# A change to a kernel

A Trainium2 kernel in raw Bass. Each change is traced through the code before it is run; then its result is given, and at the end why.

## The inputs

From the reference program:

~~~python
D_MODEL = 1024
BATCH = 1
SEQ = 1024
DEPTH = 1
HEAD_DIM = 64
FOX_HEADS = 8
FOX_WIDTH = FOX_HEADS * HEAD_DIM
MLSTM_HEADS = 8
MLSTM_QK_DIM = 32
MLSTM_V_DIM = 64
MLSTM_QK_WIDTH = MLSTM_HEADS * MLSTM_QK_DIM
MLSTM_V_WIDTH = MLSTM_HEADS * MLSTM_V_DIM
MIX_WIDTH = FOX_WIDTH + MLSTM_V_WIDTH
CONV_WIDTH = 4
FOX_BLOCK = 128
MLSTM_CHUNK = 64
SPLIT_WIDTHS = (FOX_WIDTH, FOX_WIDTH, FOX_WIDTH, FOX_HEADS,
                MLSTM_QK_WIDTH, MLSTM_QK_WIDTH, MLSTM_V_WIDTH,
                MLSTM_HEADS, MLSTM_HEADS, MLSTM_V_WIDTH)
IN_PROJ_WIDTH = sum(SPLIT_WIDTHS)
N_EXPERTS = 32
TOP_K = 4
D_EXPERT = D_MODEL
SWIGLU_ALPHA = 1.702
SWIGLU_LIMIT = 7.0
MOE_BLOCK = 128
NORM_EPS = 1e-5
kernel_name = "hymba_fox_mlstm_moe_layer"
_drawn_inputs = setup_inputs
def setup_inputs(seed: int = 0) -> dict:
    key = jax.random.key(seed)
    ks = jax.random.split(key, 20)
    n = jax.random.normal
    L = DEPTH
    return {
        "x": n(ks[0], (BATCH, SEQ, D_MODEL), jnp.float32),
        "attn_norm_w": 1.0 + 0.02 * n(ks[1], (L, D_MODEL), jnp.float32),
        "w_in": n(ks[2], (L, D_MODEL, IN_PROJ_WIDTH), jnp.float32) * D_MODEL ** -0.5,
        "fox_f_bias": 3.0 + 0.5 * n(ks[3], (L, FOX_HEADS), jnp.float32),
        "fox_q_norm_w": 1.0 + 0.02 * n(ks[4], (L, HEAD_DIM), jnp.float32),
        "fox_k_norm_w": 1.0 + 0.02 * n(ks[5], (L, HEAD_DIM), jnp.float32),
        "fox_out_norm_w": 1.0 + 0.02 * n(ks[6], (L, FOX_WIDTH), jnp.float32),
        "mlstm_conv_w": 0.5 * n(ks[7], (L, CONV_WIDTH, 2 * MLSTM_QK_WIDTH), jnp.float32),
        "mlstm_i_bias": 0.1 * n(ks[8], (L, MLSTM_HEADS), jnp.float32),
        "mlstm_f_bias": 3.0 + 0.5 * n(ks[9], (L, MLSTM_HEADS), jnp.float32),
        "mlstm_out_norm_w": 1.0 + 0.02 * n(ks[10], (L, MLSTM_V_WIDTH), jnp.float32),
        "w_out": n(ks[11], (L, MIX_WIDTH, D_MODEL), jnp.float32) * MIX_WIDTH ** -0.5,
        "moe_norm_w": 1.0 + 0.02 * n(ks[12], (L, D_MODEL), jnp.float32),
        "router_w": n(ks[13], (L, D_MODEL, N_EXPERTS), jnp.float32) * D_MODEL ** -0.5,
        "router_b": 0.01 * n(ks[14], (L, N_EXPERTS), jnp.float32),
        "expert_w_gate_up": n(ks[15], (L, N_EXPERTS, D_MODEL, 2 * D_EXPERT), jnp.float32) * D_MODEL ** -0.5,
        "expert_b_gate_up": 0.01 * n(ks[16], (L, N_EXPERTS, 2 * D_EXPERT), jnp.float32),
        "expert_w_down": n(ks[17], (L, N_EXPERTS, D_EXPERT, D_MODEL), jnp.float32) * D_EXPERT ** -0.5,
        "expert_b_down": 0.01 * n(ks[18], (L, N_EXPERTS, D_MODEL), jnp.float32),
    }
def setup_inputs(seed=0):
    import zlib
    import numpy as np
    out = dict(_drawn_inputs(seed))
    spreads = {}
    factors = {'mlstm_i_bias': 8.0, 'expert_b_gate_up': 8.0, 'expert_b_down': 8.0}
    for name, (base, spread) in spreads.items():
        noise = np.random.default_rng([zlib.crc32(name.encode()), seed]).standard_normal(out[name].shape)
        drawn = base * np.exp(spread * noise) if base else spread * noise
        out[name] = __import__('jax').numpy.asarray(drawn.astype(out[name].dtype))
    for name, factor in factors.items():
        out[name] = (out[name] * factor).astype(out[name].dtype)
    return out
~~~

## The kernel

This version passes the check below. Parts that the changes do not touch are left out, as marked.

~~~python
import math
import concourse.bass as bass
from concourse import mybir
P = 128
D = 1024
S = 1024
TT = S // P
KT = D // P
H = 8
HD = 64
QK = 32
AUG = HD + 2
SC = 2 * HD
VA = HD + 1
NE = 32
TOPK = 4
CH = 512
# ... lines 18 to 22 left out
UN = 64
NW = 3 * UN
SBMAX = S * TOPK // UN + NE
SLOTS = (SBMAX + 2) * UN
SSB = S * TOPK // NW + NE
NCH = 6
GU = 4
HC = CH // 2
C_FQ, C_FK, C_FV, C_FF, C_MQ, C_MV, C_MI, C_MF, C_MO = 0, 512, 1024, 1536, 1544, 2056, 2568, 2576, 2584
def layer_kernel(nc, A, out):
# ... lines 33 to 41 left out
    class Region:
        def __init__(self, at, size):
            self.at, self.end = at, at + size
        def take(self, name, shape, dt=f32):
# ... lines 46 to 48 left out
            t = nc.alloc_sbuf_tensor_at(name, shape, dt, offset=self.at)
            self.at += (n + 63) // 64 * 64
            assert self.at <= self.end, name
# ... lines 52 to 68 left out
    A_CONST = ext.at
    ones = ext.take("ones", [P, P])
    before = ext.take("before", [P, P])
# ... lines 72 to 77 left out
    A_TR = ext.at
    TR = ext.take("TR", [P, TT, P])
    E0 = ext.at
# ... lines 81 to 105 left out
    R = r1c.take("R", [P, S])
# ... lines 107 to 148 left out
    dY = dram("dY", [SLOTS, D])
# ... lines 150 to 228 left out
    def stage12():
# ... lines 230 to 262 left out
        with nc.Block() as block:
            @block.sync
            def _(sp):
# ... lines 266 to 289 left out
                def piece(t, s):
# ... lines 291 to 307 left out
                    elif t < TT:
# ... lines 309 to 779 left out
            def _(pe):
# ... lines 781 to 840 left out
                def piece(t, s):
# ... lines 842 to 851 left out
                    elif t < TT:
# ... lines 853 to 906 left out
    hots = Region(r3e.at, 4 * KB).take("hots", [P, H, P])
# ... lines 908 to 979 left out
    idxall = ext.take("idxall", [P, SBMAX + 2, 2], u32)
    tab = ext.take("tab", [1, SSB + 1, 3], i32)
# ... lines 982 to 985 left out
    E1 = ext.at
# ... lines 987 to 992 left out
    NUM = SBMAX + 4
# ... lines 994 to 997 left out
    iotaR = r5.take("iotaR", [P, UN])
# ... lines 999 to 1023 left out
    oneR = r5w.take("oneR", [P, 2, TOPK, UN])
    tokR = r5w.take("tokR", [P, 2, TOPK, UN], f32r)
# ... lines 1026 to 1041 left out
    r6e = Region(ext.at, 16 * KB)
    yb = r6e.take("yb", [P, 2, CH])
    yl = r6e.take("yl", [P, 2, CH])
    xg = r6e.take("xg", [P, 2, D])
    btT = Region(ext.at + 16 * KB, 2 * KB).take("btT", [P, 2, 2 * GU, NE])
    r6f = Region(ext.at + 16 * KB + 2304, nc.sbuf_usable_end - ext.at - 16 * KB - 2304)
# ... lines 1048 to 1050 left out
    sg = r6t.take("sg", [P, GU * NW])
    icur = r6f.take("icur", [P, 2], u32)
    bcur = r6f.take("bcur", [P, 2, 2 * GU])
# ... lines 1054 to 1061 left out
    def load_half(sp, c, e, hf):
        for g in range(2):
            ks = slice(hf * HK + 2 * g, hf * HK + 2 * g + 2)
            if c < GU:
                at = (c % 2) * D + (c // 2) * CH
                src = w_gu[bass.ds(e, 1), :, ks, at:at + CH]
            else:
                src = w_dn[bass.ds(e, 1), :, ks, (c - GU) * CH:(c - GU + 1) * CH]
# ... lines 1070 to 1084 left out
    def height(h):
        return P if h == 0 else UN
    def gather(pool, h):
        if h == 0:
            pool.indirect_dma_start(xg[:, 0], None, dH2, bass.IndirectOffsetOnAxis(ap=icur[:, 0:1], axis=0)).then_inc(s_xg[0], 16)
        else:
            pool.indirect_dma_start(xg[:, 1, 0:CH], None, dH2half, bass.IndirectOffsetOnAxis(ap=icur[:, 1:2], axis=0)).then_inc(s_xg[1], 16)
    HI, LO = (slice(0, P), slice(P, NW)), (slice(NW + UN, 2 * NW), slice(NW, NW + UN))
# ... lines 1093 to 1112 left out
    def stage3():
# ... lines 1114 to 1126 left out
        s_wb, s_rw, s_xr, s_st = s4("wb"), s4("rw"), [s4("x0"), s4("x1")], [s4("st0"), s4("st1")]
# ... lines 1128 to 1139 left out
        def on_sync(sp):
# ... lines 1141 to 1162 left out
            for b in range(S * TOPK // P, SLOTS // P):
                if b == S * TOPK // P:
                    sp.wait_ge(s_zero, 1)
                sp.dma_start(dY[b * P:(b + 1) * P, :].rearrange("p (a c) -> p a c", a=4), bc(zeros[:].unsqueeze(1), [P, 4, 2 * P])).then_inc(s_filled, 16)
# ... lines 1167 to 1178 left out
            for t in range(TT + 1):
# ... lines 1180 to 1191 left out
                if t >= 1:
                    sp.wait_ge(s_x1, 2 * t)
                    sp.dma_start(dX1[tok(t - 1), :], x1[:, (t - 1) % 2]).then_inc(s_st[(t - 1) % 2], 16)
# ... lines 1195 to 1200 left out
            for i in range(2):
                sp.wait_ge(s_st[i], 16 * HT)
                sp.wait_ge(s_sh[i], 16 * HT)
        def on_gpsimd(pool):
# ... lines 1205 to 1208 left out
            for at in (MROW, MROW + H):
                link(pool.affine_select(out=hots[:], in_=hots[:], compare_op=ALU.not_equal, fill=1.0,
                                        base=-at, pattern=[[-1, H], [0, P]], channel_multiplier=1))
# ... lines 1212 to 1253 left out
            pool.iota(iotaR[:], pattern=[[1, UN]], base=0, channel_multiplier=0, allow_small_or_imprecise_dtypes=True)
# ... lines 1255 to 1275 left out
            for i in range(2):
                pool.wait_ge(s_st[i], 16 * HT)
# ... lines 1278 to 1290 left out
        def on_scalar(act):
# ... lines 1292 to 1402 left out
            act.activation(idxall[0:UN, :, 0], ps[7][0:UN, 0:SBMAX + 2], ACT.Copy).then_inc(s_ix, 1)
            act.activation(idxall[UN:P, :, 0], ps[7][0:UN, 1:SBMAX + 3], ACT.Copy).then_inc(s_ix, 1)
            act.activation(idxall[0:UN, :, 1], ps[7][0:UN, 2:SBMAX + 4], ACT.Copy, scale=2.0).then_inc(s_ix, 1)
            act.activation(idxall[UN:P, :, 1], ps[7][0:UN, 2:SBMAX + 4], ACT.Identity, scale=2.0, bias=onec[0:UN, 0:1]).then_inc(s_ix, 1)
# ... lines 1407 to 1410 left out
        def on_vector(dve):
# ... lines 1412 to 1491 left out
            def residual(t, c):
# ... lines 1493 to 1495 left out
                if c == 0 and t >= 2:
                    dve.wait_ge(s_st[t % 2], 16 * (t // 2))
# ... lines 1498 to 1519 left out
            for t in range(TT):
# ... lines 1521 to 1528 left out
                if t in (3, 4):
                    dve.wait_ge(s_bt, 2)
                    at = 32 if t == 3 else 96
                    rows = slice(at, at + NE)
# ... lines 1533 to 1547 left out
            link(dve.tensor_scalar(nb[:], totals, 1.0 / UN, (UN - 1.0) / (2 * UN), ALU.mult, ALU.add))
# ... lines 1549 to 1552 left out
            link(dve.scalar_tensor_tensor(out=rank[:], in0=bc(bs[:].unsqueeze(1), [P, TT, NE]), scalar=float(UN), in1=ps[6][:, 0:TT * NE].rearrange("p (t e) -> p t e", e=NE), op0=ALU.mult, op1=ALU.add))
            link(dve.tensor_tensor(prod[:].rearrange("p (t k) e -> p t k e", k=TOPK), sel[:].rearrange("p (t k) e -> p t k e", k=TOPK), bc(rank[:].unsqueeze(2), [P, TT, TOPK, NE]), ALU.mult))
            link(dve.tensor_reduce(posf[:], prod[:], X, ALU.add))
            link(dve.tensor_scalar(posu[:], posf[:], 1.0 / UN, -(UN - 1.0) / (2 * UN), ALU.mult, ALU.add))
            link(dve.tensor_scalar(posu[:], posu[:], MAGIC, None, ALU.add))
            link(dve.tensor_scalar(posu[:], posu[:], -MAGIC, None, ALU.add))
            link(dve.scalar_tensor_tensor(out=posr[:], in0=posu[:], scalar=-float(UN), in1=posf[:], op0=ALU.mult, op1=ALU.add))
            for t in range(TT):
# ... lines 1561 to 1563 left out
                dve.tensor_tensor(oneR[:, t % 2], bc(iotaR[:].unsqueeze(1), [P, TOPK, UN]), bc(posr[:, ks].unsqueeze(2), [P, TOPK, UN]), ALU.is_equal).then_inc(s_one_r, 1)
# ... lines 1565 to 1586 left out
            dve.tensor_scalar(entf[:, 1:2], entf[:, 1:2], float(SBMAX - 1), None, ALU.min).then_inc(s_tab, 1)
# ... lines 1588 to 1593 left out
            dve.tensor_copy(tab[:].rearrange("a s j -> a j s"), ps[3][0:1, 0:3 * UN].rearrange("a (j s) -> a j s", j=3)[:, :, 0:SSB + 1]).then_inc(s_blocks, 1)
# ... lines 1595 to 1598 left out
        def on_tensor(pe):
# ... lines 1600 to 1616 left out
            def maxima_of_group(g):
# ... lines 1618 to 1621 left out
                for b in range(2):
# ... lines 1623 to 1625 left out
                    for i in range(per):
# ... lines 1627 to 1629 left out
                        for at, to in (((0, t * P), (t * P, w)) if t else ((0, w),)):
                            last = pe.matmul(o[:, i * w + at:i * w + to], QA[0:MROW, 0, head, tok(t)], KA[0:MROW, head, at:to], start=False, stop=i == per - 1 and to == w)
# ... lines 1632 to 1774 left out
            router(TT - 1)
            pe.wait_ge(s_bt, 1)
            for g in range(2):
                for i in range(2 * GU):
                    a, j = i // 4, i % 4
                    rows, at = slice(64 * a, 64 * a + NE), g * CH + j * P
                    last = pe.transpose(ps[a][:, (4 * g + i % 4) * NE:(4 * g + i % 4 + 1) * NE], braw[rows, at:at + P], ident[rows, rows])
            last.then_inc(s_bT, 1)
            pe.wait_ge(s_on, 1)
            for t in range(TT - 1):
                later_tiles(t)
            pe.matmul(ps[6][:, 0:NE], beforeR[:], selS[:, 0], start=False, stop=False)
            pe.matmul(ps[6][:, NE:(TT - 1) * NE], beforeR[:], selS[:, 1:TT - 1].rearrange("p t e -> p (t e)"), start=False, stop=False)
            later_tiles(TT - 1)
            pe.matmul(ps[6][:, (TT - 1) * NE:TT * NE], beforeR[:], selS[:, TT - 1], start=False, stop=True).then_inc(s_rank, 1)
            for t in range(TT):
                pe.wait_ge(s_tok_r, t + 1)
                pe.wait_ge(s_one_u, t + 1)
                for k in range(TOPK):
                    last = pe.matmul(ps[7][0:UN, 0:NUM], tokR[:, t % 2, k], oneU[:, t % 2, k], start=t == 0 and k == 0, stop=t == TT - 1 and k == TOPK - 1)
                last.then_inc(s_list, 1)
            pe.wait_ge(s_diag, 1)
            pe.matmul(ps[2][:, 0:SSB + 1], ones[:], diag[:], start=True, stop=True).then_inc(s_exp, 1)
            pe.wait_ge(s_tab, 1)
            for j in range(3):
                last = pe.matmul(ps[3][0:1, j * UN:j * UN + SSB + 1], entf[:, j:j + 1], ident[:, 0:SSB + 1], start=True, stop=True)
            last.then_inc(s_tb, 1)
            pe.wait_ge(s_ix, 4)
            for h in range(2):
                pe.wait_ge(s_xg[h], 16)
                tokens(pe, h)
        return on_sync, on_gpsimd, on_scalar, on_vector, on_tensor
    YR = 4
    r7 = Region(A_X, 128 * KB)
    yk = r7.take("yk", [P, YR, TOPK, D])
    acc = r7.take("acc", [P, TT, D])
    G3 = r7.take("G3", [P, TT, 3 * NE], f32r)
    GT = r7.take("GT", [P, S], f32r)
    bdr = r7.take("bdr", [P, D])
    bd3 = r7.take("bd3", [P, D], f32r)
    gdiag = r7.take("gdiag", [P, TT, P])
    def stage6():
        def s6(n):
            return sem("s6_" + n)
        s_mm, s_ea, s_up = s6("mm"), s6("evict_act"), s6("up")
        s_waited = s6("waited")
        held.extend([s_xT, s_xhi, s_x, s_blocks])
        s_a, s_aT, s_ahi, s_act = s6("a"), s6("aT"), s6("ahi"), s6("act")
        s_sg, s_clip = s6("sg"), s6("clip")
        s_ecur, s_hot, s_bcur, s_bu = s6("expert_now"), s6("hot"), s6("bias_now"), s6("bias_used")
        s_st, s_y0, s_warm = [s6("st0"), s6("st1")], s6("y0"), s6("warm")
        held.extend([*s_raw[0], *s_raw[1], *s_raw[2], s_hi, s_w, s_ic, *s_xg])
        s_yl = s6("left_rows")
        G2, N2, GN, N4 = 2 * GU, 2 * NCH, 4 * GU, 4 * NCH
        def s7(n):
            return sem("s7_" + n)
        s_x1, s_picked, s_sum, s_sent = [s7("x0"), s7("x1")], [[s7(f"y{i}{k}") for k in range(TOPK)] for i in range(YR)], s7("acc"), s7("out")
        s_gd = s7("gates_diagonal")
        s_bd, s_bhi, s_blo, s_g3, s_gT, s_gt, s_yb, s_xb = s7("bias"), s7("bias_hi"), s7("bias_lo"), s7("gates3"), s7("gates_turned"), s7("gates_kept"), s7("y_bias"), s7("x_bias")
        HI_ALL, LEFT = slice(0, NW), slice(P, 2 * P)
        yfold = lo2[0:UN]
        def pick(n):
            return n // 8, n % 8 // 4, n % 4
        def superblocks(eng, narrow, wide):
            eng.wait_ge(s_blocks, 2)
            n = eng.value_load(nblk[0:1, 0:1], min_val=1, max_val=SSB)
            with eng.Fori(0, SSB) as s:
                with eng.If(s < n):
                    two = eng.value_load(tab[0:1, bass.ds(s, 1), 2:3], min_val=0, max_val=1)
                    with eng.If(two > 0):
                        wide(s)
                    with eng.Else():
                        narrow(s)
                with eng.Else():
                    eng.nop()
            return n
        def on_sync(sp):
            def wait(s_, value):
                sp.wait_ge(s_, value)
                sp.sem_inc(s_waited, 1)
# ... lines 1855 to 1886 stand in the diff
            load(sp, 4, 0)
            sp.wait_ge(s_w, 5)
            load_half(sp, 5, 0, 0)
            sp.wait_ge(s_y0, 1)
            for j in range(2):
                sp.dma_start(dY[0:P, j * CH:(j + 1) * CH], yb[:, j]).then_inc(s_st[j], 16)
            n = superblocks(sp, narrow, wide)
            for t in range(TT):
                sp.wait_ge(s_xb, t + 1)
                sp.dma_start(out2[tok(t), :], acc[:, t]).then_inc(s_sent, 16)
            sp.wait_ge(s_sent, 16 * TT)
            for i in range(3):
                for hf in range(2):
                    wait(s_raw[i][hf], n * 64 + (64 if i < 2 or hf == 0 else 32))
        def on_gpsimd(pool):
            def wait(s_, value):
                pool.wait_ge(s_, value)
                pool.sem_inc(s_waited, 1)
            def columns(e):
                pool.tensor_copy(bcur[:], btT[:, :, :, bass.ds(e, 1)].rearrange("p g i a -> p g (i a)")).then_inc(s_bcur, 1)
            def biases(at, e, count):
                columns(e)
                pool.tensor_copy(ecur[:], expert[:, at]).then_inc(s_ecur, 1)
                wait(s_ecur, count)
                pool.tensor_scalar(hot_e[:], bc(rowkey[:].unsqueeze(2), [P, 2, P]), ecur[:, 0:1], None, ALU.is_equal).then_inc(s_hot, 1)
            def begin(s):
                fb = pool.value_load(tab[0:1, bass.ds(s + 1, 1), 1:2], min_val=0, max_val=SBMAX - 1)
                en = pool.value_load(tab[0:1, bass.ds(s + 1, 1), 0:1], min_val=0, max_val=NE - 1)
                wait(s_xT, s * 2 + 2)
                wait(s_xg[1], s * 16 + 16)
                pool.tensor_copy(icur[:], idxall[:, bass.ds(fb, 1)].rearrange("p u a -> p (u a)")).then_inc(s_ic, 1)
                wait(s_ic, s + 2)
                for h in range(2):
                    gather(pool, h)
                return en
            def narrow(s):
                en = begin(s)
                wait(s_bu, s + 1)
                biases(bass.ds(s + 1, 1), en, s + 2)
            def wide(s):
                en = begin(s)
                for i in range(G2):
                    at = (i % 2) * HC
                    wait(s_up, s * GN + (8 * (i // 4) + 4 + i % 4 + 1))
                    wait(s_a, s * G2 + (2 + max(0, i - 1)))
                    pool.tensor_scalar(u1[:, at:at + NW], zz[:, i % 2], LIMIT + 1.0, 1.0 - LIMIT, ALU.min, ALU.max).then_inc(s_clip, 1)
                wait(s_bu, s + 1)
                biases(bass.ds(s + 1, 1), en, s + 2)
            pool.sem_inc(s_hot, 1)
            pool.sem_inc(s_ecur, 1)
            columns(0)
            n = superblocks(pool, narrow, wide)
            wait(s_xg[0], n * 16 + 16)
            wait(s_xg[1], n * 16 + 16)
            def residual(t):
                pool.dma_start(acc[:, t], dX1[tok(t), :]).then_inc(s_x1[t % 2], 16)
            wait(s_hi, n * N2 + 6)
            wait(s_w, n * N2 + 5)
            for g in range(3):
                pool.dma_start(bdr[NE * g:NE * g + NE], b_dn).then_inc(s_bd, 16)
            residual(0)
            residual(1)
            for i in range(2):
                wait(s_st[i], n * 32 + 16)
            for t in range(TT):
                if t >= YR:
                    pool.wait_ge(s_sum, (TOPK - 1) * (t - YR + 1))
                    pool.wait_ge(s_yb, t - YR + 1)
                for k in range(TOPK):
                    pool.indirect_dma_start(yk[:, t % YR, k], None, dY, bass.IndirectOffsetOnAxis(ap=pos[:, t * TOPK + k:t * TOPK + k + 1], axis=0)).then_inc(s_picked[t % YR][k], 16)
                if t + 2 < TT:
                    pool.wait_ge(s_x1[t % 2], 16 * (t // 2 + 1))
                    residual(t + 2)
        def on_scalar(act):
            def act_hi(s, a):
                act.wait_ge(s_aT, s * G2 + (a + 1) * 4)
                act.activation(A2[:, 4 * a:4 * a + 4, HI[0]], ps[4 + a].rearrange("p (k c) -> p k c", k=4), ACT.Copy, scale=1.0 / ALPHA).then_inc(s_ahi, 4)
            def block_hi(s, i):
                act.wait_ge(s_a, s * G2 + (2 + i + 1))
                act.activation(A2[:, i, HI_ALL], qa[:, (i % 2) * HC:(i % 2) * HC + NW], ACT.Copy, scale=1.0 / ALPHA).then_inc(s_ahi, 1)
            def begin(s):
                act.wait_ge(s_warm, s + 1)
                act.activation(warm[:], onec[:], ACT.Silu).then_inc(s_warm, 1)
            def round_half(s, c, hf):
                if hf == 0:
                    act.wait_ge(s_mm, s * N4 + (4 * c + 4))
                act.wait_ge(s_raw[c % 3][hf], s * 64 + 32 * ((c + 3) // 3 + 1))
                split_hi(act, c % 3, hf)
            def round_next(s, c, late=None):
                round_half(s, c, 0)
# ... lines 1977 to 1984 stand in the diff
                        tokens_hi(act, c - GU, s * 2 + (c - GU + 3))
                    act.wait_ge(s_mm, s * N4 + (4 * c + 4))
                    if c < GU and c % 2 == 0:
                        act.wait_ge(s_a, s * G2 + (2 + 2 * c))
                        act.activation(sg[:, 0:CH], ps[0], ACT.Silu, scale=ALPHA).then_inc(s_ea, 8)
                    if c >= GU:
                        act.wait_ge(s_st[c % 2], s * 32 + 16)
                        act.activation(yb[:, c % 2], ps[2 * (c % 2)], ACT.Copy).then_inc(s_ea, 4)
                    if c == 2:
# ... lines 1994 to 1999 stand in the diff
                a, g, j = pick(n)
                if g == 1:
                    block_hi(s, 4 * a + j)
                    return
                act.wait_ge(s_up, s * GN + (n + 1))
# ... lines 2005 to 2010 stand in the diff
                    a, g, j = pick(n)
                    i, at = 4 * a + j, (n % 2) * NW
                    act.wait_ge(s_mm, s * N4 + (n + 1))
                    if n >= 2:
                        act.wait_ge(s_up, s * GN + (n - 1))
                    act.activation(lo2[:, at:at + NW], ps[n % 4][:, NW:2 * NW], ACT.Identity, bias=bcur[:, g, i:i + 1]).then_inc(s_ea, 1)
                    if n >= 1:
                        passed_on(s, n - 1)
                    if j == 1 and n > 4:
                        round_half(s, n // 4 - 1, 1)
                    if j == 3 and n < GN - 1:
                        round_half(s, n // 4, 0)
                passed_on(s, GN - 1)
                round_next(s, GU - 1)
                for c in range(GU, NCH):
                    tokens_hi(act, c - GU, s * 2 + (c - GU + 3))
                    act.wait_ge(s_mm, s * N4 + (4 * c + 2))
                    act.wait_ge(s_st[c % 2], s * 32 + 16)
                    act.activation(yb[:, c % 2], ps[2 * (c % 2)], ACT.Copy).then_inc(s_ea, 2)
# ... lines 2030 to 2036 stand in the diff
            act.wait_ge(s_w, n * N2 + 5)
            for t in range(TT):
                act.activation(gdiag[:, t], ident[:], ACT.Copy, scale=g4[:, t, 0:1]).then_inc(s_gd, 1)
            act.wait_ge(s_bd, 48)
            act.activation(bd3[0:3 * NE], bdr[0:3 * NE], ACT.Copy).then_inc(s_bhi, 1)
            act.wait_ge(s_gT, 1)
            act.activation(GT[0:3 * NE], pair(3, S)[0:3 * NE], ACT.Copy).then_inc(s_gt, 1)
        def on_vector(dve):
            def act_lo(s, a):
                dve.wait_ge(s_ahi, s * G2 + (a + 1) * 4)
                dve.scalar_tensor_tensor(out=A2[:, 4 * a:4 * a + 4, LO[0]], in0=ps[4 + a].rearrange("p (k c) -> p k c", k=4), scalar=1.0 / ALPHA,
                                         in1=A2[:, 4 * a:4 * a + 4, HI[0]].bitcast(f32), op0=ALU.mult, op1=ALU.subtract).then_inc(s_act, 4)
            def block_lo(s, i):
                dve.wait_ge(s_ahi, s * G2 + (i + 1))
                for h in range(2):
                    last = dve.scalar_tensor_tensor(out=A2[:, i, LO[h]], in0=qa[:, (i % 2) * HC:(i % 2) * HC + NW][:, HI[h]], scalar=1.0 / ALPHA,
                                                    in1=A2[:, i, HI[h]].bitcast(f32), op0=ALU.mult, op1=ALU.subtract)
                last.then_inc(s_act, 1)
            def second_half(s, c):
                split_lo(dve, (c + 2) % 3, 1, s * N2 + (2 * (c + 2) + 2))
            def first_half(s, c):
                split_lo(dve, c % 3, 0, s * N2 + (2 * (c + 3) + 1))
            def narrow(s):
                dve.sem_inc(s_clip, G2)
                dve.wait_ge(s_yl, s * 2 + 2)
                dve.sem_inc(s_yl, 2)
                for c in range(NCH):
                    if c >= GU:
                        tokens_lo(dve, c - GU, s * 2 + (c - GU + 3))
                    if c == GU - 1:
                        act_lo(s, 0)
                    if c < GU and c % 2 == 1:
                        dve.wait_ge(s_mm, s * N4 + (4 * c + 4))
                        dve.wait_ge(s_a, s * G2 + (2 * c))
                        dve.tensor_scalar(u1[:], ps[2], LIMIT + 1.0, 1.0 - LIMIT, ALU.min, ALU.max).then_inc(s_up, 8)
                        dve.wait_ge(s_up, s * GN + (4 * c + 4))
                        dve.wait_ge(s_ea, s * N4 + (4 * c + 12))
                        dve.scalar_tensor_tensor(out=qa[:], in0=sg[:, 0:CH], scalar=TOP, in1=u1[:], op0=ALU.min, op1=ALU.mult).then_inc(s_a, 4)
                    second_half(s, c)
                    if c == GU - 1:
                        act_lo(s, 1)
                    first_half(s, c)
            def wide(s):
                for n in range(GN):
                    a, g, j = pick(n)
                    i, at = 4 * a + j, (n % 2) * NW
                    dve.wait_ge(s_ea, s * N4 + (n + 9))
                    if n >= 2 and pick(n - 2)[1] == 0:
                        dve.wait_ge(s_sg, s * G2 + (4 * pick(n - 2)[0] + pick(n - 2)[2] + 1))
                    dve.tensor_tensor(zz[:, n % 2, HI[0]], ps[n % 4][:, HI[0]], lo2[:, at + UN:at + NW], ALU.add)
                    dve.tensor_tensor(zz[:, n % 2, HI[1]], ps[n % 4][:, HI[1]], lo2[:, at:at + UN], ALU.add).then_inc(s_up, 1)
                    if n == 8:
                        block_lo(s, 3)
                    if g == 1:
                        if j >= 1:
                            block_lo(s, i - 1)
                        dve.wait_ge(s_clip, s * G2 + (i + 1))
                        dve.wait_ge(s_sg, s * G2 + (i + 1))
                        dve.scalar_tensor_tensor(out=qa[:, (i % 2) * HC:(i % 2) * HC + NW], in0=sg[:, j * NW:(j + 1) * NW], scalar=TOP, in1=u1[:, (i % 2) * HC:(i % 2) * HC + NW], op0=ALU.min, op1=ALU.mult).then_inc(s_a, 1)
                    if j == 0 and n >= 4:
                        first_half(s, n // 4 - 1)
                    if j == 2 and n < GN - 4:
                        second_half(s, n // 4)
                block_lo(s, G2 - 1)
                second_half(s, GU - 1)
                first_half(s, GU - 1)
                for c in range(GU, NCH):
                    tokens_lo(dve, c - GU, s * 2 + (c - GU + 3))
                    second_half(s, c)
                    dve.wait_ge(s_ea, s * N4 + (4 * c + 12))
                    dve.wait_ge(s_st[c % 2], s * 32 + 16)
                    dve.tensor_tensor(yl[0:UN, c % 2], ps[2 * (c % 2) + 1][0:UN], yfold, ALU.add).then_inc(s_yl, 1)
                    first_half(s, c)
            dve.sem_inc(s_a, 2)
            dve.sem_inc(s_ea, 8)
            dve.sem_inc(s_act, 2)
            dve.sem_inc(s_yl, 2)
            split_lo(dve, 1, 0, 3)
            split_lo(dve, 1, 1, 4)
            split_lo(dve, 2, 0, 5)
            dve.memset(yb[:], 0.0).then_inc(s_y0, 1)
# ... lines 2118 to 2135 left out
        def on_tensor(pe):
# ... lines 2137 to 2141 left out
            def product(s, o, c, left, ks):
                for k in ks:
                    if k % HK == 0:
                        pe.wait_ge(s_w, s * N2 + (2 * c + 1 + k // HK))
                    last = mm3(pe, o, left[:, k, HI[0]], left[:, k, LO[0]], VH[:, c % 3, k], VL[:, c % 3, k], c >= GU and k == 0, k == KT - 1)
# ... lines 2147 to 2160 left out
            def begin(s):
                pe.wait_ge(s_x, s * 2 + 2)
                pe.wait_ge(s_hot, s + 1)
            def narrow(s):
                begin(s)
                for c in range(NCH):
                    if c == NCH - 1:
                        next_tokens(1, s)
                    pe.wait_ge(s_ea, s * N4 + (4 * c + 4))
                    if c in (GU - 1, NCH - 1):
                        pe.wait_ge(s_up, s * GN + 4 * (c - 1))
                    o = ps[2 * (c % 2)]
                    if c < GU:
                        biased = bias_in(o, c)
                        if c == GU - 1:
# ... lines 2176 to 2179 left out
                    elif c == GU:
# ... lines 2181 to 2189 left out
            def wide(s):
                begin(s)
                for n in range(GN):
                    a, g, j = pick(n)
                    c, o = n // 4, ps[n % 4]
                    if n in (0, 2):
                        pe.wait_ge(s_ea, s * N4 + (2 * n + 4))
                        pe.wait_ge(s_yl, s * 2 + (n // 2 + 1))
# ... lines 2198 to 2212 left out
                for c in range(GU, NCH):
                    next_tokens(c - GU, s)
                    pe.wait_ge(s_up, s * GN + (2 * (c - GU) + 14))
                    o = ps[2 * (c % 2)]
                    if c == GU:
# ... lines 2218 to 2289 left out
~~~

## The check

Each version is built for the chip and then run in the instruction-level simulator with its race detector on. The run must end, and the outputs must be finite and agree with the reference within bounds. A version can fail by a data race, a semaphore race, a deadlock, NaN or inf, wrong values, a read of memory that it has not written, or a refusal by the build. The simulator fills memory that was never written with NaN and refuses most reads of bytes that still belong to an earlier tile. The race detector takes semaphore waits and drains, with what follows from them, as order. Queue order serves between TensorE's matmuls and transposes, except in the row-tile case below; on another engine it does not order a compute instruction's write after an earlier compute instruction's read, whatever the distance. It also counts as data races, when nothing orders them, two engines on one PSUM bank and 32-partition quadrant, reads included; two matmuls from different row tiles of one tiling mode into one bank and quadrant; and two Pool instructions in which different Q7 cores both read or both write the same 16 partitions, the cores being counted from each operand's start partition. A wait on an engine's compute instruction covers its earlier compute instructions. Most reads of SBUF or PSUM bytes last written under another tensor's name are refused, padding included.

## Change 1, to the kernel above

~~~diff
--- before.py
+++ after.py
@@ -1855,32 +1855,19 @@
             def begin(s):
                 e = sp.value_load(tab[0:1, bass.ds(s, 1), 0:1], min_val=0, max_val=NE - 1)
                 en = sp.value_load(tab[0:1, bass.ds(s + 1, 1), 0:1], min_val=0, max_val=NE - 1)
-                fb = sp.value_load(tab[0:1, bass.ds(s, 1), 1:2], min_val=0, max_val=SBMAX - 1)
-                return e, en, fb
+                return e, en
             def narrow(s):
-                e, en, fb = begin(s)
+                e, en = begin(s)
                 for c in range(NCH):
                     wait(s_w, s * N2 + (2 * (c + 2) + 2))
                     load_half(sp, (c + 5) % NCH, e if c == 0 else en, 1)
-                    if c >= GU:
-                        wait(s_ea, s * N4 + (4 * c + 12))
-                        for q in range(2):
-                            at = (c - GU) * CH + q * HC
-                            sp.dma_start(dY[bass.ds(fb * UN, P), at:at + HC], yb[:, c % 2, q * HC:(q + 1) * HC]).then_inc(s_st[c % 2], 16)
                     wait(s_w, s * N2 + (2 * (c + 3) + 1))
                     load_half(sp, c, en, 0)
             def wide(s):
-                e, en, fb = begin(s)
+                e, en = begin(s)
                 for c in range(NCH):
                     wait(s_w, s * N2 + (2 * (c + 2) + 2))
                     load_half(sp, (c + 5) % NCH, e if c == 0 else en, 1)
-                    if c >= GU:
-                        for h in range(2):
-                            if h == 0:
-                                wait(s_ea, s * N4 + (4 * c + 10))
-                            else:
-                                wait(s_yl, s * 2 + (c - GU + 3))
-                            sp.dma_start(dY[bass.ds(fb * UN + h * P, height(h)), (c - GU) * CH:(c - GU + 1) * CH], (yb[:, c % 2], yl[0:UN, c % 2])[h]).then_inc(s_st[c % 2], 16)
                     wait(s_w, s * N2 + (2 * (c + 3) + 1))
                     load_half(sp, c, en, 0)
             sp.wait_ge(s_w, 4)
@@ -1977,8 +1964,19 @@
                 if late is not None:
                     late()
                 round_half(s, c, 1)
+            def first_row(s):
+                return act.value_load(tab[0:1, bass.ds(s, 1), 1:2], min_val=0, max_val=SBMAX - 1)
+            def send(fb, s, c):
+                act.wait_ge(s_ea, s * N4 + (4 * c + 12))
+                for q in range(2):
+                    at = (c - GU) * CH + q * HC
+                    act.dma_start(dY[bass.ds(fb * UN, P), at:at + HC], yb[:, c % 2, q * HC:(q + 1) * HC]).then_inc(s_st[c % 2], 16)
+            def send_left(fb, s, c):
+                act.wait_ge(s_yl, s * 2 + (c - GU + 3))
+                act.dma_start(dY[bass.ds(fb * UN + P, UN), (c - GU) * CH:(c - GU + 1) * CH], yl[0:UN, c % 2]).then_inc(s_st[c % 2], 16)
             def narrow(s):
                 begin(s)
+                fb = first_row(s)
                 act.sem_inc(s_sg, G2)
                 for c in range(NCH):
                     if c >= GU:
@@ -1994,6 +1992,8 @@
                         act_hi(s, 0)
                     if c == GU - 1:
                         round_next(s, c, lambda: act_hi(s, 1))
+                    elif c >= GU:
+                        round_next(s, c, lambda: send(fb, s, c))
                     else:
                         round_next(s, c)
             def passed_on(s, n):
@@ -2005,6 +2005,7 @@
                 act.activation(sg[:, j * NW:(j + 1) * NW], zz[:, n % 2], ACT.Silu, scale=ALPHA).then_inc(s_sg, 1)
             def wide(s):
                 begin(s)
+                fb = first_row(s)
                 act.wait_ge(s_bcur, s + 1)
                 act.wait_ge(s_yl, s * 2 + 2)
                 for n in range(GN):
@@ -2030,7 +2031,11 @@
                     act.wait_ge(s_mm, s * N4 + (4 * c + 4))
                     act.wait_ge(s_yl, s * 2 + (c - GU + 2))
                     act.activation(yfold, ps[2 * (c % 2) + 1][UN:2 * UN], ACT.Copy).then_inc(s_ea, 2)
-                    round_next(s, c)
+                    round_half(s, c, 0)
+                    act.wait_ge(s_ea, s * N4 + (4 * c + 10))
+                    act.dma_start(dY[bass.ds(fb * UN, P), (c - GU) * CH:(c - GU + 1) * CH], yb[:, c % 2]).then_inc(s_st[c % 2], 16)
+                    send_left(fb, s, c)
+                    round_half(s, c, 1)
             act.activation(warm[:], onec[:], ACT.Silu).then_inc(s_warm, 1)
             n = superblocks(act, narrow, wide)
             act.wait_ge(s_hi, n * N2 + 6)
~~~

### Trace

1. Hunks in order.
 - `on_sync.begin`: drops the `fb` load from `tab` and returns `e, en`.
 - SP `narrow`: drops `wait(s_ea, ...4*c+12)` and two `dY` stores from `yb` that increment `s_st[c % 2]`.
 - SP `wide`: drops the waits on `s_ea` (4c+10) and `s_yl`, and the stores of `yb` and `yl`.
 - ACT: adds `first_row` (a `tab` load), `send` and `send_left`; `narrow` loads `fb`.
 - ACT `narrow`: for c = 4 and 5, `send` runs between the two rounded halves.
 - ACT `wide`: loads `fb`; after `yfold` it runs round_half 0, a wait on `s_ea`, the `yb` store, `send_left`, then round_half 1.

2. New operands. `tab` is written by `dve.tensor_copy(tab...)` with `s_blocks`. ACT reaches `first_row` only inside `superblocks`, after `eng.wait_ge(s_blocks, 2)`, and it already loads column 2 of the same row there. Column 1 is inside `[1, SSB + 1, 3]`. The largest row touched is (SBMAX-1)*64 + 128 + 64 = (SBMAX+2)*64 = SLOTS, so the left store ends exactly at the end of `dY`. The DMA page of the Trainium skill puts DMAs from ACT on the hardware generator, and these are plain fp32 SBUF to DRAM copies with no cast or accumulate. The operands are legal.

3. Does `send` wait for the right `yb` in `narrow`? `s_ea` starts at 8 from `dve.sem_inc(s_ea, 8)`. Block 0: the sg activation at c=0 adds 8 (16), c=2 adds 8 (24), c=4 adds 4 (28), c=5 adds 4 (32). The wait is 4*4+12 = 28 at c=4 and 32 at c=5. The block total is 24 = N4, so for s=7 the c=4 value is 168+28 = 196, again that activation's own increment. The increment sits on the activation, so the DMA reads finished bytes. Both are met without another engine.

4. The same in `wide`. Sixteen `lo2` activations take 8 to 24. At c=4 the `yb` copy adds 2 (26) and `yfold` adds 2 (28). The wait before the `yb` store is 4*4+10 = 26, reached at the `yb` copy. At c=5: 30 and 32, wait 30. Could 26 be met without the `yb` copy, because DVE's 8 come at another time? Without those 8, ACT's increments through `yfold` make 20, below 26; with them, ACT's increments come in order. No other increment can meet it.

5. `s_st` counts. SP's initial `sp.dma_start(dY[0:P, ...], yb[:, j])` gives 16 each. `narrow` adds 2*16 from q = 0, 1; `wide` adds 16 (`yb`) and 16 (`yl`). So s_st[i] is 16+32n after n blocks, and Pool waits `n * 32 + 16`. Now SP and ACT both increment it: is that a semaphore race? ACT's first store on s_st[c%2] in block 0 follows its own `act.wait_ge(s_st[c % 2], s * 32 + 16)`, which is 16, so SP's increment is already complete. In later blocks the wait is for the full sum, which needs both stores of the previous block. No wait asks for an intermediate value that either of two stores in flight could supply. DVE's wait for s*32+16 may run after ACT's new store has begun to increment, but that level had already been reached before ACT wrote `yb`. It closes.

6. Reuse of the buffers. `yb[:, 0]` is rewritten in block s+1 at c=4 after s_st[0] >= 32(s+1)+16, i.e. both stores of block s have landed. `yl[0:UN, 0]` is rewritten by DVE after `dve.wait_ge(s_st[c % 2], s * 32 + 16)`. `yb[:, 1]` and `yl[:, 1]` follow s_st[1]. Issue order on ACT's queue is not used anywhere.

7. Overlapping rows of `dY`. A narrow block writes 128 rows from fb*64 and the next block may start at the second 64. The later store must land last. Block s+1's c=4 store follows ACT's s_st[0] wait before the `yb` write, which covers block s's columns 0:512; s_st[1] covers 512:1024. The left store follows DVE's `s_yl`, whose writer waited on the same semaphore. The order holds in DRAM too.
 Zero fill in stage 3 went out on SP, as did the initial zero of rows 0:128. Where `s_filled` is waited is left out. Any SP wait for it ahead of stage 6's initial stores reaches ACT: SP issues the initial store after it, that store's completion gives the 16, and ACT waits for 16. The removed SP lines hold no `s_filled` wait.

8. Can `send_left` deadlock ACT against DVE? In `wide` at c=4 ACT waits s_yl >= 2s+3. DVE before that increment needs: `tokens_lo(..., 2s+3)`, matching ACT's `tokens_hi` earlier at c=4; `second_half(s, 4)` with count 2*6+2 = 14; `s_ea` 28, ACT's `yfold`; `s_st`. Which rounded half is 14? The drain `s_hi, n * N2 + 6` says six halves precede the loop. round_half(s,0,0) is the 7th, so round_half(s,c,hf) is 2c+7+hf, and 14 is round_half(s,3,1), done by `round_next(s, GU - 1)`. DVE's `first_half(s, 3)` needs 13, also done.
 At c=5: `first_half(s, 4)` needs 15 = round_half(s,4,0), before the send; `second_half(s, 5)` needs 16 = round_half(s,4,1), after send_left(4) but before send_left(5). yl(4) needs neither 15 nor 16. In the earlier wide part, halves 8, 10 and 12 come at n = 5, 9, 13, ahead of all this. No cycle.
 The final `s_yl` value 2s+4 is reached by c=5, and the next narrow waits 2(s+1)+2 = 2s+4. Consistent.

9. `round_half(s, c, 0)` ahead of the send needs `s_mm` 4c+4, already awaited, and `s_raw`. For c=4 that is s*64 + 32*((7)//3+1) = 96 on raw[1][0]: two initial loads make 64, and SP's `load_half(sp, 1, en, 0)` in this block makes 96. SP issues it after s_w 2*(1+3)+1 = 9, i.e. DVE's first_half(s,1), long before. For c=5, raw[2][0] likewise at 2*(2+3)+1 = 11. SP no longer stands on `s_ea`.

10. What did SP's removed waits protect? After them came `wait(s_w, ... 2*(c+3)+1)` and `load_half(sp, c, en, 0)`. The `s_w` wait names DVE's first_half(s,c) on the raw slot c%3, whose count in turn needs ACT's round_half(s,c,0). Both readers of the raw half are finished by it, so `s_ea` was not needed. The half-1 load stood before the removed waits anyway. `s_waited` gets fewer increments, yet narrow and wide already gave it different amounts, so no fixed count could have hung on it; no printed line waits on it.

11. The tail. Pool waits both `s_st` for n*32+16 before gathering `dY`, which covers ACT's last stores with their full counts. ACT's stage 7 writes go to `gdiag`, `bd3` and `GT` in the A_X region, whereas `yb` and `yl` are in `ext`. Late stores read undisturbed bytes. If `n` blocks end before SSB, the Else arm issues only a `nop`.

12. Weighing. The riskiest new access is the `yl` store, issued by ACT while it also feeds DVE; `act.wait_ge(s_yl, s * 2 + (c - GU + 3))` orders the data, and DVE's requirements at that point all precede it on ACT. The `yb` stores are ordered by `s_ea`, and reuse and DRAM overlap by `s_st`. No fault was found; the forecast is that the version passes, with slight doubt for left-out helpers.

Verdict before the run: it passes the check (chance of passing: 88 in 100).

### Result

The version passed the check. It also gave the right result on a Trainium2 chip.

## Why change 1 passed

A near version failed with a data race:

~~~text
RaceCondition: Single-core race (core 0)
READ(yb_194) without proper synchronization with prior op WRITE(yb_194) which is Activation instruction #541, but this READ is only synchronized with Activation instructions through #537. The current op is SDMA packets on HWDGE queue of Activation (qActDynamicHW) engines 0,1,2,3,4,5,6,7,8,9,10,11,12,13,14,15 (#0 on engine 0).
Prior Instruction I-5751 : ACT Activation out=[dt.float32@yb_194_set:[[1024, 128], [1, 512]]] in=[dt.float32@banks0_1_set:[[1024, 128], [1, 512]], 0, 1, 0] func=ActivationFunctionType.Copy  update:S[s6_evict_act]+=2
[cut]
~~~

From that version to this one:

~~~diff
--- before.py
+++ after.py
@@ -1969,5 +1969,7 @@
             def send(fb, s, c):
                 act.wait_ge(s_ea, s * N4 + (4 * c + 12))
-                act.dma_start(dY[bass.ds(fb * UN, P), (c - GU) * CH:(c - GU + 1) * CH], yb[:, c % 2]).then_inc(s_st[c % 2], 16)
+                for q in range(2):
+                    at = (c - GU) * CH + q * HC
+                    act.dma_start(dY[bass.ds(fb * UN, P), at:at + HC], yb[:, c % 2, q * HC:(q + 1) * HC]).then_inc(s_st[c % 2], 16)
             def send_left(fb, s, c):
                 act.wait_ge(s_yl, s * 2 + (c - GU + 3))
@@ -2031,4 +2033,5 @@
                     act.activation(yfold, ps[2 * (c % 2) + 1][UN:2 * UN], ACT.Copy).then_inc(s_ea, 2)
                     round_half(s, c, 0)
+                    act.wait_ge(s_ea, s * N4 + (4 * c + 10))
                     act.dma_start(dY[bass.ds(fb * UN, P), (c - GU) * CH:(c - GU + 1) * CH], yb[:, c % 2]).then_inc(s_st[c % 2], 16)
                     send_left(fb, s, c)
~~~

The easiest place to break is the wide arm. ACT writes `yb[:, c % 2]` with an activation and then starts the DMA that reads it. Being on the same queue does not make the activation complete. `act.wait_ge(s_ea, s * N4 + (4 * c + 10))` does: at s=0, c=4 it asks for 26, made of the initial 8, sixteen `lo2` increments and the 2 of the `yb` copy. ACT's increments come in order and `yfold`'s 2 come after that copy's, so the count cannot reach 26 before the copy has completed.

The near version lacks that wait; the `s_yl` wait in `send_left` comes after the store. Its message names an ACT Activation with `func=ActivationFunctionType.Copy` from `banks0_1`, a [128, 512] write of `yb_194` and `s6_evict_act += 2`. That fits the wide `yb` copy (the narrow one adds 4), likely at c=4. The reader is a DMA on `qActDynamicHW`, synchronized only through #537, short of #541. `narrow` has its wait in `send` in both versions; the split into two stores supplies 32 on `s_st`, which the `s * 32 + 16` waits need.

The deciding rule comes from the message and the checker: an ACT-issued DMA needs a completion wait that covers ACT's own earlier write, or an explicit drain.

The trace in hindsight. The forecast was right. Step 4 decided it: it took the wait of 26 (30 at c=5) and showed that it needs the `yb` copy's increment. Step 12 puts the `yl` store first as the riskiest, while the near version broke at the wide `yb` store, which steps 4 and 12 also close. Step 7 rests on the left-out `s_filled` wait, and step 11's separation of A_X from `ext` on left-out addresses. The run shows no race or deadlock there in the simulator, and the chip result was also right.

To carry over. When a DMA that reads a buffer moves onto the queue of the engine that writes it, check on every arm that a wait that covers the write, at a value that cannot be reached before that write has completed, or an explicit drain, precedes the DMA.
